# A change to a kernel

A Trainium2 kernel in Tile for eight cores. Each change is traced through the code before it is run; then its result is given, and at the end why.

## The inputs

From the reference program:

~~~python
D_MODEL = 1024
BATCH = 1
SEQ = 256
DEPTH = 1
GRID_W = 64
CTX_LEN = 256
D_MIX = D_MODEL
N_MIXERS = 4
W_GROUP = D_MIX // N_MIXERS
N_SUB = 4
D_SUB = W_GROUP // N_SUB
OFF_A_X = 0
OFF_A_G = W_GROUP
OFF_B = 2 * W_GROUP
OFF_C = 3 * W_GROUP
OFF_D = 4 * W_GROUP
D_IN = 6 * W_GROUP
RG_CONV = 4
RG_C = 8.0
POOL_WINDOWS = (2, 4, 8, 16)
CONF_KERNEL = 31
N_EXPERTS = 32
TOP_K = 4
D_FF = D_MODEL
SWIGLU_LIMIT = 7.0
SWIGLU_ALPHA = 1.702
MOE_BLOCK = 256
EPS = 1e-6
kernel_name = "hybrid_rglru_pool_fourier_conformer_moe_dit"
_first_inputs = setup_float32
_narrow_inputs = setup_float32
~~~

The reference program's inputs, by name, type and shape, before any split over the cores:

~~~text
x: bfloat16 [1, 256, 1024]
c: bfloat16 [1, 1024]
ctx: bfloat16 [1, 256, 1024]
c_ctx: bfloat16 [1024]
w_mod: bfloat16 [1, 1024, 6144]
b_mod: bfloat16 [1, 6144]
norm1_g: bfloat16 [1, 1024]
norm2_g: bfloat16 [1, 1024]
w_in: bfloat16 [1, 1024, 1536]
b_in: bfloat16 [1, 1536]
conv_a_w: bfloat16 [1, 2, 4, 256]
conv_a_b: bfloat16 [1, 2, 256]
w_rg_r: bfloat16 [1, 2, 4, 64, 64]
b_rg_r: bfloat16 [1, 2, 4, 64]
w_rg_i: bfloat16 [1, 2, 4, 64, 64]
b_rg_i: bfloat16 [1, 2, 4, 64]
rg_lambda: bfloat16 [1, 2, 256]
w_pool: bfloat16 [1, 4, 64, 64]
b_pool: bfloat16 [1, 4, 64]
pool_scale: bfloat16 [1, 256]
w_four: bfloat16 [1, 4, 64, 64]
b_four: bfloat16 [1, 4, 64]
conv_d_w: bfloat16 [1, 31, 256]
conv_d_b: bfloat16 [1, 256]
ln_d_g: bfloat16 [1, 256]
ln_d_b: bfloat16 [1, 256]
w_pw: bfloat16 [1, 256, 256]
b_pw: bfloat16 [1, 256]
w_out: bfloat16 [1, 1024, 1024]
b_out: bfloat16 [1, 1024]
w_router: bfloat16 [1, 1024, 32]
b_router: bfloat16 [1, 32]
w_gu: bfloat16 [1, 32, 1024, 2048]
b_gu: bfloat16 [1, 32, 2048]
w_down: bfloat16 [1, 32, 1024, 1024]
b_down: bfloat16 [1, 32, 1024]
final_norm_g: bfloat16 [1024]
~~~

## The kernel

This version passes the check below. Parts that the changes do not touch are left out, as marked.

~~~python
import numpy as np
import ml_dtypes
import concourse.bass as bass
import concourse.tile as tile
from concourse import mybir
from concourse.replica_groups import PhysicalAddress, get_dma_mask_from_physical, logical_to_physical_core_id
BF = mybir.dt.bfloat16
F32 = mybir.dt.float32
AF = mybir.ActivationFunctionType
ALU = mybir.AluOpType
AX = mybir.AxisListType
EPS = 1e-6
ALL8 = [list(range(8))]
C8 = ("core_a", "core_b", "hbm")
C4 = ("core_a", "core_b")
CAP = 64
def input_shard_spec():
    return {
        "w_mod": (None, None, C8),
        "b_mod": (None, C8),
        "conv_a_w": (None, None, None, C4),
        "conv_a_b": (None, None, C4),
        "w_rg_r": (None, None, C4, None, None),
        "b_rg_r": (None, None, C4, None),
        "w_rg_i": (None, None, C4, None, None),
        "b_rg_i": (None, None, C4, None),
        "rg_lambda": (None, None, C4),
        "w_pool": (None, C4, None, None),
        "b_pool": (None, C4, None),
        "pool_scale": (None, C4),
        "w_four": (None, C4, None, None),
        "b_four": (None, C4, None),
        "conv_d_w": (None, None, C4),
        "conv_d_b": (None, C4),
        "ln_d_g": (None, C4),
        "ln_d_b": (None, C4),
        "w_out": (None, None, C8),
        "b_out": (None, C8),
        "w_gu": (None, C8, None, None),
        "b_gu": (None, C8, None),
        "w_down": (None, C8, None, None),
        "b_down": (None, C8, None),
    }
def _pos():
    q = 256
    omega = 1.0 / (10000.0 ** (np.arange(q, dtype=np.float32) / q))
    t = np.arange(256)
    def emb(p):
        ang = p.astype(np.float32)[:, None] * omega[None, :].astype(np.float32)
        return np.concatenate([np.sin(ang), np.cos(ang)], -1)
    return np.concatenate([emb(t // 64), emb(t % 64)], -1).astype(np.float32)
def _bf(a):
    return np.ascontiguousarray(np.asarray(a, dtype=np.float32).astype(ml_dtypes.bfloat16))
def _tiles(a):
    n = a.shape[0] // 128
    return a.reshape(n, 128, -1).transpose(1, 0, 2)
def _consts():
    c = {}
    ps = _pos()
# ... lines 60 to 85 left out
    cc, sc = np.cos(a64) / 8.0, -np.sin(a64) / 8.0
    ident = np.eye(128)
    cent = np.concatenate([np.eye(64) - 1 / 64.0] * 2, 0)
    sel = np.zeros((128, 2, 32))
# ... lines 90 to 92 left out
    sel = sel.reshape(128, 64)
    c["cA"] = _bf(np.concatenate([ident, cent, np.concatenate([cc] * 2, 0), np.concatenate([sc] * 2, 0), sel, mk], 1))
    return c
def kernel(tc, ins, outs):
# ... lines 97 to 100 left out
    V, S, G, T, SP = nc.vector, nc.scalar, nc.gpsimd, nc.tensor, nc.sync
# ... lines 102 to 104 left out
    with tc.sbuf_pool(name="per", bufs=1) as per, tc.sbuf_pool(name="wts", bufs=28) as wts:
# ... lines 106 to 108 left out
        def pt(shape, dt, name, tag=None):
            kw = dict(tag=tag) if tag else {}
            return per.tile(shape, dt, name=name, **kw)
        def et(shape, dt, name, tag=None):
            kw = dict(tag=tag) if tag else {}
            return ear.tile(shape, dt, name=name, **kw)
        def lt_(shape, dt, name, tag=None):
            kw = dict(tag=tag) if tag else {}
            return late[0].tile(shape, dt, name=name, **kw)
        ms = tc.manual_schedule(engines={mybir.EngineType.Activation, mybir.EngineType.DVE, mybir.EngineType.PE})
        ms.__enter__()
        SYNC = mybir.DependencyInfo(mybir.DependencyClass.Sync, mybir.DependencyReason.DATA)
# ... lines 121 to 123 left out
        def wload(out, in_, free=False):
            d = SP.dma_start(out=out, in_=in_)
            if hold:
                tc.add_manual_dep(d.ins, hold.pop().ins.name, SYNC, reason="the exchange goes first")
            if len(flight) >= 3 and not free and not lgp_i:
                tc.add_manual_dep(d.ins, flight[-3].ins.name, SYNC, reason="bounded weight stream")
            if lgp_i:
                tc.add_manual_dep(d.ins, lgp_i[0].ins.name, SYNC, reason="the exchange goes first")
            flight.append(d)
        rows8 = lambda a: a.rearrange("(k p) -> k p", p=128)
        rowsC = pt([16, 128], BF, "rowsC")
        rowsN = pt([14, 128], BF, "rowsN")
# ... lines 136 to 142 left out
        S.dma_start(out=cA[:], in_=dram["cA"][:, :])
        S.dma_start(out=remb[:], in_=dram["remb"][:, :])
        S.dma_start(out=rowsC[0:8, :], in_=rows8(ins["c"][0, :]))
        S.dma_start(out=rowsC[8:16, :], in_=rows8(ins["c_ctx"][:]))
# ... lines 147 to 176 left out
        SP.dma_start(out=xb[:, 0, :], in_=xin[0])
        SP.dma_start(out=pos[0:64, :], in_=dram["pos"][:, :])
        SP.dma_start(out=xb[:, 1, :], in_=xin[1])
# ... lines 180 to 189 left out
        brow = pt([1, 64], BF, "brow")
        def load_win(i, g):
            return SP.dma_start(out=win[:, :, i, :], in_=wv[:, :, g, bass.ds(sub_s, 1), :].rearrange("p k o c -> p k (o c)"))
        gu_t, dn_t = {}, {}
        def wpiece(kind, e, i, g=0):
            if kind == "gu":
                src = ins["w_gu"][0, e].rearrange("(k p) (g f c) -> p k g f c", p=128, g=2, f=4)
                w = wts.tile([128, 8, 256], BF, name=f"gu{e}{i}{g}", tag="w")
# ... lines 198 to 201 left out
            elif e == 0 and i == 2:
                src = ins["w_down"][0, e].rearrange("(f p) n -> p f n", p=128)
                if g == 0:
                    dn_t[e, i] = wts.tile([128, 2, 1024], BF, name="dn02", tag="w")
                ns = (slice(0, 768), slice(768, 1024))[g]
                wload(dn_t[e, i][:, :, ns], src[:, 4:6, ns], free=(g == 0))
            elif e < 3:
                src = ins["w_down"][0, e].rearrange("(f p) n -> p f n", p=128)
                w = wts.tile([128, 2, 1024], BF, name=f"dn{e}{i}", tag="w")
                wload(w[:], src[:, 2 * i:2 * i + 2, :])
                dn_t[e, i] = w
            else:
                src = ins["w_down"][0, e].rearrange("(f p) n -> p f n", p=128)
                q, f0, f1 = PIECES[i]
                w = wts.tile([128, f1 - f0, 256], BF, name=f"dn{e}{i}", tag="w")
                wload(w[:], src[:, f0:f1, 256 * q:256 * q + 256])
                dn_t[e, i] = w
        PIECES = [(0, 0, 8), (1, 0, 8), (2, 0, 8), (3, 0, 4), (3, 4, 8)]
        GU = lambda e, fs: [("gu", e, i, g) for i in fs for g in range(2)]
        DN = lambda e: [("dn", e, i) for i in range(4)]
# ... lines 222 to 224 left out
        seq = iter(seq + GU(3, (1, 2, 3)) + [("dn", 3, i) for i in range(5)])
        def wnext(n=1):
            for _ in range(n):
                s = next(seq, None)
                if s is not None:
                    wpiece(*s)
# ... lines 231 to 234 left out
        load_win(5, 4)
        ident, cent = cA[:, 0:128], cA[:, 128:192]
        ccm, scm, sel = cA[0:64, 192:256], cA[0:64, 256:320], cA[:, 320:384].rearrange("p (n m) -> p n m", n=2)
        mk = cA[:, 384:386]
        onest, trit, iotat = pt([128, 128], BF, "ones"), pt([128, 128], BF, "tri"), pt([128, 128], BF, "iota")
        j64 = pt([128, 64], BF, "j64")
        ones, tri, iota = onest[:], trit[:], iotat[:]
        V.memset(ones, 1.0)
        V.memset(j64[:], 1.0 / 64)
        one1 = ones[0:1, 0:1]
        with tc.psum_pool(name="psum", bufs=2) as ps0:
            class _PS:
                def tile(self, shape, dt, name, tag, bufs=None):
                    tag = {"mm": "A", "mc": "B", "tr": "C"}.get(tag, tag)
                    return ps0.tile(shape, dt, name=name, tag=tag, bufs={"A": 4, "B": 2, "C": 2}[tag])
            ps = _PS()
            pdum = ps.tile([128, 512], F32, "pdum", "B")
            def warm(n, src):
                for _ in range(n):
                    T.matmul(pdum[:, 0:src.shape[-1]], lhsT=ident, rhs=src[:], start=True, stop=True)
            ssq = pt([128, 4], F32, "ssq")
            junk = et([128, 1024], BF, "junk")
# ... lines 257 to 260 left out
            pE = [ps.tile([128, 512], F32, name=f"pE{n}", tag="mm") for n in range(2)]
            def add_pos(n):
                V.tensor_add(xb[:, n, 512:1024], xb[:, n, 512:1024], pos[:])
                V.tensor_add(xb[:, n, 0:512], xb[:, n, 0:512], pE[n][:])
            def rstd(a):
                S.activation(rst[:, a:a + 2], ssq[:, a:a + 2], AF.Ln, scale=1.0 / 1024, bias=epsb[:])
                S.activation(rst[:, a:a + 2], rst[:, a:a + 2], AF.Exp, scale=-0.5)
            uT = [et([128, 8, 256], BF, f"xT{a}") for a in range(2)]
            def scale_t(a, n, src):
                V.tensor_scalar(src[:, n, :], src[:, n, :], rst[:, 2 * a + n:2 * a + n + 1], None, ALU.mult)
                pT = ps.tile([128, 8, 128], BF, name="pT", tag="tr")
                for k in range(8):
                    T.transpose(pT[:, k, :], src[:, n, 128 * k:128 * k + 128], ident)
                return pT
            def evac(a, n, pT, ev):
                ev(uT[a][:, :, 128 * n:128 * n + 128], pT[:])
            pA = ps.tile([128, 16], BF, name="pA", tag="mm")
# ... lines 278 to 302 left out
            pM = ps.tile([128, 6, 2], F32, name="pM", tag="mm")
            mod_i = {}
            def mod_mm(j):
                for k in range(8):
                    mod_i[j, k] = T.matmul(pM[:, j, :], lhsT=wmod[j // 2][:, k, 128 * (j % 2):128 * (j % 2) + 128], rhs=cT[:, :, k], start=(k == 0), stop=(k == 7))
            for j in range(4):
                mod_mm(j)
            pP = ps.tile([128, 22], BF, name="pP", tag="mm")
# ... lines 311 to 321 left out
            pT01 = ps.tile([128, 8, 128], BF, name="pT", tag="tr")
# ... lines 323 to 328 left out
            tc.add_manual_dep(held.ins, last_mod.ins.name, SYNC, reason="the exchange of the modulation goes first")
# ... lines 330 to 385 left out
            pQ = ps.tile([128, 24], BF, name="pQ", tag="mc")
# ... lines 387 to 409 left out
            for j in range(4):
                di = G.tensor_scalar(dga[:, j, :], ident, colA[:, j:j + 1], None, ALU.mult)
                tc.add_manual_dep(di.ins, sh1_i.ins.name, SYNC, reason="after the exchange of the modulation")
# ... lines 413 to 421 left out
            KO = (0, 1, 2, 3, 4, 7, 6, 5)
            for a in (0, 1):
                pX = ps.tile([128, 256], F32, name="pX", tag="mm")
# ... lines 425 to 440 left out
            pd2 = ps.tile([128, 256], F32, name="pd2", tag="mm")
# ... lines 442 to 445 left out
            pcv = ps.tile([128, 2, 256], F32, name="pcv", tag="mc")
            for j in range(4):
                mi = T.matmul(pcv[:], lhsT=dga[:, j, :], rhs=xa[:, :, 1 + j:257 + j], start=(j == 0), stop=(j == 3))
                for x1i in xa_i:
                    tc.add_manual_dep(mi.ins, x1i.ins.name, SYNC, reason="convolution input")
            xcb = pt([128, 512], BF, "xcb")
            S.activation(xcb[:], pcv[:].rearrange("p a t -> p (a t)"), AF.Identity, bias=colA[:, 4:5])
            pd1 = ps.tile([128, 256], F32, name="pd1", tag="mm")
            for k in range(8):
                T.matmul(pd1[:], lhsT=wsl(k, 5, 2), rhs=uT[0][:, k, :], start=(k == 0), stop=(k == 7))
            pr = ps.tile([128, 512], F32, name="pr", tag="mm")
            T.matmul(pr[:], lhsT=wrg[:, 0, :], rhs=xcb[:], start=True, stop=True)
            pi = ps.tile([128, 512], F32, name="pi", tag="mm")
# ... lines 459 to 471 left out
            pg = ps.tile([64, 256], F32, name="pg", tag="mc")
            for k in range(8):
                T.matmul(pg[:], lhsT=win[:, k, 2, :], rhs=uT[0][:, k, :], start=(k == 0), stop=(k == 7))
            pv = ps.tile([128, 256], F32, name="pv", tag="mm")
# ... lines 476 to 486 left out
            for d in (G.tensor_copy(dft[:, 1, 0::2], dft[:, 0, 0::2]), G.tensor_scalar(dft[:, 1, 1::2], dft[:, 0, 1::2], -1.0, None, ALU.mult)):
                tc.add_manual_dep(d.ins, gv_i.ins.name, SYNC, reason="the gelu goes first")
            V.scalar_tensor_tensor(ig[:], ig[:], 1.0, xcb[:], ALU.add, ALU.mult)
            pQe = ps.tile([128, 8], BF, name="pQe", tag="tr")
# ... lines 491 to 503 left out
            pbc = ps.tile([128, 2, 128], F32, name="pbc", tag="mm")
            vq = pt([128, 256], BF, "vq")
            S.activation(vq[64:128, :], pv[64:128, :], AF.Square)
            pq = ps.tile([128, 256], F32, name="pq", tag="mm")
# ... lines 508 to 530 left out
            pcw = ps.tile([64, 2, 64], F32, name="pcw", tag="tr")
            T.matmul(pcw[:, 0, :], lhsT=ccm, rhs=wpf[:, 1, :], start=True, stop=True)
            T.matmul(pcw[:, 1, :], lhsT=scm, rhs=wpf[:, 1, :], start=True, stop=True)
            pb = ps.tile([64, 256], F32, name="pb", tag="mc")
# ... lines 535 to 537 left out
            pc = ps.tile([64, 512], F32, name="pc", tag="mm")
# ... lines 539 to 549 left out
            py = ps.tile([128, 256], F32, name="py", tag="mm")
            T.matmul(py[64:128, :], lhsT=wpf[:, 0, :], rhs=pbs[:], start=True, stop=True)
            pyc = ps.tile([64, 256], F32, name="pyc", tag="mm")
# ... lines 553 to 561 left out
            pwT = ps.tile([128, 2, 256], BF, name="pwT", tag="tr")
# ... lines 563 to 567 left out
            pN = ps.tile([128, 10], BF, name="pN", tag="tr")
            T.transpose(pN[:], rowsM[:], ident[0:10, 0:10])
            warm(5, wdum)
            pwd = ps.tile([128, 4, 128], F32, name="pwd", tag="mm")
# ... lines 572 to 598 left out
            pbo = ps.tile([128, 1], F32, name="pbo", tag="mm")
# ... lines 600 to 606 left out
            pxs = ps.tile([128, 256], BF, name="pxs", tag="tr")
            for n in range(2):
                T.transpose(pxs[:, 128 * n:128 * n + 128], xs[:, n, :], ident)
            plp = ps.tile([32, 1], F32, name="plp", tag="tr")
# ... lines 611 to 621 left out
            py2 = ps.tile([128, 256], F32, name="py2", tag="mm")
# ... lines 623 to 630 left out
            plg = ps.tile([128, 2, 33], F32, name="plg", tag="mm")
            px2 = ps.tile([128, 2, 128], BF, name="px2", tag="tr")
# ... lines 633 to 645 left out
            pbg = ps.tile([128, 64], BF, name="pbg", tag="tr")
# ... lines 647 to 654 left out
            for hh in range(2):
                pg2 = ps.tile([128, 512], F32, name="pg2", tag="mm")
# ... lines 657 to 670 left out
            plc = ps.tile([128, 32], F32, name="plc", tag="tr")
            T.matmul(plc[:], lhsT=onef[0:32, 0:1].to_broadcast([32, 128]), rhs=lgd[:], start=True, stop=False)
            T.matmul(plc[:], lhsT=ones[0:1, :], rhs=br[:], start=False, stop=True)
            warm(6, x2p)
            rs2 = lt_([128, 2], F32, "rs2")
            S.activation(rs2[:], lg[:, :, 32], AF.Ln, scale=1.0 / 1024, bias=epsb[:])
            S.activation(rs2[:], rs2[:], AF.Exp, scale=-0.5)
            lt = lt_([128, 2, 32], F32, "lt")
            m8 = lt_([128, 2, 8], F32, "m8")
# ... lines 680 to 682 left out
            mkl = lt_([128, 2, 4], BF, "mkl")
            loc = lt_([128, 2, 3, 4], F32, "loc")
            x2r = lt_([128, 2, 8, 128], BF, "x2r", tag="L4c")
            x2v = x2a[:].rearrange("p r (n d) -> p n r d", n=2)
            e0 = pid_v * 4
            for n in range(2):
                V.scalar_tensor_tensor(lt[:, n, :], lg[:, n, 0:32], rs2[:, n:n + 1], plc[:], ALU.mult, ALU.add)
            for n in range(2):
                V.max(m8[:, n, :], lt[:, n, :])
            for n in range(2):
                V.tensor_scalar(mkl[:, n, :], lt[:, n, bass.ds(e0, 4)], m8[:, n, 3:4], None, ALU.is_ge)
            S.activation(x2r[:, 0, :, :], x2v[:, 0, :, :], AF.Copy, scale=rs2[:, 0:1])
            V.tensor_scalar(x2r[:, 1, :, :], x2v[:, 1, :, :], rs2[:, 1:2], None, ALU.mult)
            S.preload_act_table_set(SET0)
            ppos = ps.tile([128, 2, 4], F32, name="ppos", tag="tr")
            T.matmul(ppos[:, 0, :], lhsT=tri, rhs=mkl[:, 0, :], start=True, stop=True)
            T.matmul(ppos[:, 1, :], lhsT=tri, rhs=mkl[:, 1, :], start=True, stop=False)
            T.matmul(ppos[:, 1, :], lhsT=ones, rhs=mkl[:, 0, :], start=False, stop=True)
            posm = lt_([128, 2, 4], BF, "posm")
            V.scalar_tensor_tensor(posm[:], ppos[:], 1.0, mkl[:], ALU.add, ALU.mult)
            P = pt([128, 2, 4, CAP], BF, "P", tag="av")
            for a, b in ((0, 1), (1, 4)):
                V.tensor_tensor(P[:, :, a:b, :], iota[:, 0:CAP].unsqueeze(1).unsqueeze(1).to_broadcast([128, 2, b - a, CAP]), posm[:, :, a:b].unsqueeze(3).to_broadcast([128, 2, b - a, CAP]), ALU.is_equal)
            xe = lt_([128, 8, 4 * CAP], BF, "xe", tag="L8")
            zall = lt_([128, 8, 256], BF, "zall")
            act_cm = tc.sbuf_pool(name="act", bufs=2)
# ... lines 709 to 711 left out
            at_t, yb_t = {}, {}
            def gather_evac(k, lo, hi, src, dve):
                if dve:
                    V.tensor_scalar(xe[:, k, lo:hi], src, G2[:, k:k + 1], sh2[:, k:k + 1], ALU.mult, ALU.add)
                else:
                    S.activation(xe[:, k, lo:hi], src, AF.Identity, bias=sh2[:, k:k + 1], scale=G2[:, k:k + 1])
            for kk in range(2):
                pe = ps.tile([128, 4, CAP], F32, name="pe", tag="mm")
# ... lines 720 to 722 left out
                for k in range(4):
                    gather_evac(4 * kk + k, 0, CAP, pe[:, k, :], kk == 0)
            for hh in range(2):
                S.copy(g2r[:, 512 * hh:512 * hh + 512], pg2s[hh][:])
            bdg = pt([4, 1024], BF, "bdg", tag="dft")
            bdg_i = G.tensor_mul(bdg[:], bdn[:], g2r[0:4, :])
            def gate_up(e, fq):
                if fq == 0:
                    at_t[e] = actp.tile([128, 8, CAP], BF, name="at")
                at = at_t[e]
                pgu = pse.tile([128, 2, 2, CAP], F32, name="pgu", tag="B")
                for g in range(2):
                    w = gu_t[e, fq, g]
                    for f in range(2):
                        for k in range(8):
                            T.matmul(pgu[:, g, f, :], lhsT=w[:, k, 128 * f:128 * f + 128], rhs=xe[:, k, CAP * e:CAP * e + CAP], start=(k == 0), stop=(k == 7))
                bgb = lambda g: bgu[:, e, g, 2 * fq:2 * fq + 2].unsqueeze(2).to_broadcast([128, 2, CAP])
                gt = actp.tile([128, 2, CAP], F32, name="gt")
                up = actp.tile([128, 2, CAP], F32, name="up")
                sg2 = actp.tile([128, 2, CAP], F32, name="sg2")
                V.tensor_add(gt[:], pgu[:, 0, :, :], bgb(0))
                V.tensor_add(up[:], pgu[:, 1, :, :], bgb(1))
                V.tensor_single_scalar(gt[:], gt[:], 7.0, ALU.min)
                S.activation(sg2[:], gt[:], AF.Tanh, scale=0.851)
                V.tensor_scalar(up[:], up[:], -7.0, 7.0, ALU.max, ALU.min)
                V.scalar_tensor_tensor(up[:], up[:], 1.0, gt[:], ALU.add, ALU.mult)
                V.scalar_tensor_tensor(at[:, 2 * fq:2 * fq + 2, :], sg2[:], 1.0, up[:], ALU.add, ALU.mult)
            gate_up(0, 0)
            for k in range(8):
                pe = ps.tile([128, 3 * CAP], F32, name="pe", tag="mm")
                for n in range(2):
                    T.matmul(pe[:], lhsT=x2r[:, n, k, :], rhs=P[:, n, 1:4, :].rearrange("p e c -> p (e c)"), start=(n == 0), stop=(n == 1))
                gather_evac(k, CAP, 4 * CAP, pe[:], k % 2 == 0)
            V.tensor_scalar(nm[:], m8[:, :, 0], -1.0, None, ALU.mult)
            for n in range(2):
# ... lines 758 to 761 left out
            tc.add_manual_dep(zi.ins, bdg_i.ins.name, SYNC, reason="after the expert biases")
            XS = ((0, 1024), (1024, 1536), (1536, 2048))
            ysx = [ys4[:, a:b].rearrange("p (n d) -> p n d", n=2) for a, b in XS]
            yrx = [yr4[:, a:b].rearrange("p (n d) -> p n d", n=2) for a, b in XS]
            def down(e):
                yp = [pse.tile([CAP, 512], F32, name=f"yp{dh}", tag="C") for dh in range(2)]
                for f in range(8):
                    for dh in range(2):
                        T.matmul(yp[dh][:], lhsT=at_t[e][:, f, :], rhs=dn_t[e, f // 2][:, f % 2, 512 * dh:512 * dh + 512], start=(f == 0), stop=(f == 7))
                yb = actp.tile([CAP, 1024], BF, name="yb")
                for dh in range(2):
                    V.scalar_tensor_tensor(yb[:, 512 * dh:512 * dh + 512], yp[dh][:], gsl[:, e:e + 1], g2r[0:CAP, 512 * dh:512 * dh + 512], ALU.mult, ALU.mult)
                yb_t[e] = yb
            def combine(e):
                for n in range(2):
                    lh = PT[:, e, 128 * n:128 * n + 128]
                    T.matmul(acc[n][:], lhsT=lh, rhs=yb_t[e][:, 0:512], start=False, stop=False)
                    for q in (2, 3):
                        T.matmul(acc_cols(n, q), lhsT=lh, rhs=yb_t[e][:, 256 * q:256 * q + 256], start=False, stop=False)
            pair = pt([128, 4, 32], F32, "pair")
            pr32 = pt([128, 32], F32, "pr32")
            V.tensor_reduce(pr32[:], ident.rearrange("p (a c) -> p c a", a=4), AX.X, ALU.add)
            V.tensor_copy(pair[:], pr32[:].unsqueeze(1).to_broadcast([128, 4, 32]))
            for n in range(2):
                V.scalar_tensor_tensor(ex[:, n, :], lt[:, n, :], m8[:, n, 3:4], ex[:, n, :], ALU.is_ge, ALU.mult, accum_out=ss[:, n:n + 1])
            V.reciprocal(ss[:], ss[:])
            for n in range(2):
                V.tensor_scalar(loc[:, n, 1, :], ex[:, n, bass.ds(e0, 4)], ss[:, n:n + 1], None, ALU.mult)
            glb = lt_([128, 2, 4], BF, "glb")
            V.tensor_copy(glb[:], loc[:, :, 1, :])
            hl = lt_([128, 2, 4, 2], BF, "hl")
            V.tensor_scalar(hl[:, :, :, 0], loc[:, :, 1, :], 0.5, None, ALU.mult)
            V.scalar_tensor_tensor(hl[:, :, :, 1], loc[:, :, 1, :], 0.5, hl[:, :, :, 0], ALU.mult, ALU.subtract)
            mka = lt_([128, 2, 32], BF, "mka")
            for n in range(2):
                V.tensor_scalar(mka[:, n, :], lt[:, n, :], m8[:, n, 3:4], None, ALU.is_ge)
            gate_up(0, 1)
            PT = pt([CAP, 4, 256], BF, "PT", tag="hs")
            GT = lt_([4, 256], BF, "GT")
            for n in range(2):
                ptt = ps.tile([CAP, 4, 128], BF, name="ptt", tag="tr")
                for e in range(4):
                    T.transpose(ptt[:, e, :], P[:, n, e, :], ident)
                S.copy(PT[:, :, 128 * n:128 * n + 128], ptt[:])
            gate_up(0, 2)
            pfg = ps.tile([128, 256], F32, name="pfg", tag="mm")
            T.matmul(pfg[:], lhsT=remb[:, 512:768:2], rhs=fg4[:], start=True, stop=True)
            fg = pt([128, 256], BF, "fg")
            S.copy(fg[:], pfg[:])
            pgs = ps.tile([CAP, 4, 2], F32, name="pgs", tag="mm")
            for e in range(4):
                for n in range(2):
                    T.matmul(pgs[:, e, :], lhsT=P[:, n, e, :], rhs=hl[:, n, e, :], start=(n == 0), stop=(n == 1))
            gsl = lt_([CAP, 4], F32, "gsl")
            V.tensor_reduce(gsl[:], pgs[:], AX.X, ALU.add)
            pct = ps.tile([128, 32], F32, name="pct", tag="mm")
            for n in range(2):
                T.matmul(pct[:], lhsT=ones, rhs=mka[:, n, :], start=(n == 0), stop=(n == 1))
            cnt = lt_([128, 1], F32, "cnt")
            cnti = lt_([128, 5], mybir.dt.int32, "cnti")
            V.tensor_reduce(cnt[:], pct[:], AX.X, ALU.max)
            V.tensor_copy(cnti[:, 0:1], cnt[:])
            V.tensor_copy(cnti[:, 1:5], pct[:, bass.ds(e0, 4)])
            selx = lt_([128, 2, 32], BF, "selx")
            V.memset(selx[:], 0.0)
            for n in range(2):
                V.tensor_copy(selx[:, n, n::2], ident[:, bass.ds(pid_v * 16, 16)])
            pgt = ps.tile([4, 2, 128], BF, name="pgt", tag="mm")
            for n in range(2):
                T.transpose(pgt[:, n, :], glb[:, n, :], ident)
            S.copy(GT[:], pgt[:].rearrange("e n t -> e (n t)"))
            gate_up(0, 3)
            acc.extend(pse.tile([128, 512], F32, name=f"acc{i}", tag="A") for i in range(4))
            def acc_cols(n, q):
                return acc[n][:, 256 * q:256 * q + 256] if q < 2 else acc[q][:, 256 * n:256 * n + 256]
            for e in range(1, 4):
# ... lines 838 to 840 left out
                else:
                    for n in range(2):
                        T.matmul(acc[n][:], lhsT=GT[:, 128 * n:128 * n + 128], rhs=bdg[:, 0:512], start=True, stop=False)
                        for q in (2, 3):
                            T.matmul(acc_cols(n, q), lhsT=GT[:, 128 * n:128 * n + 128], rhs=bdg[:, 256 * q:256 * q + 256], start=(n == 0), stop=False)
                down(e - 1)
                for fq in range(1, 4):
                    gate_up(e, fq)
            combine(2)
            S.preload_act_table_set(SET6)
            yb = actp.tile([CAP, 1024], BF, name="yb")
            cc_cm = tc.collective(replica_groups=ALL8, shared_outs=[yr4[:], zall[:]], sems=4)
            cc = cc_cm.__enter__()
            if True:
                yq = [None] * 4
                def last_down(i):
                    q, f0, f1 = PIECES[i]
                    if f0 == 0:
                        yq[q] = pse.tile([CAP, 256], F32, name="yq", tag="C")
                    for f in range(f0, f1):
                        T.matmul(yq[q][:], lhsT=at_t[3][:, f, :], rhs=dn_t[3, i][:, f - f0, :], start=(f == 0), stop=(f == 7))
                    if f1 == 8:
                        qs = slice(256 * q, 256 * q + 256)
                        V.scalar_tensor_tensor(yb[:, qs], yq[q][:], gsl[:, 3:4], g2r[0:CAP, qs], ALU.mult, ALU.mult)
                def last_combine(q):
                    for n in range(2):
                        T.matmul(acc_cols(n, q), lhsT=PT[:, 3, 128 * n:128 * n + 128], rhs=yb[:, 256 * q:256 * q + 256], start=False, stop=(q == 1 or q > 1 and n == 1))
                def send(x):
                    if x == 0:
                        S.copy(ysx[x][:, 0, :], acc[0][:])
                        V.tensor_copy(ysx[x][:, 1, :], acc[1][:])
                    else:
                        S.copy(ysx[x], acc[x + 1][:].rearrange("p (n d) -> p n d", n=2))
                    return cc.remote_dma_broadcast_einops(yrx[x].rearrange("p n d -> p (n d)"), ysx[x].rearrange("p n d -> p (n d)"), remote_sem=cc.sems[x], rearrange="R (S a) f -> S (R a) f")
                last_down(0)
# ... lines 876 to 880 left out
                pz = pse.tile([128, 256], F32, name="pz", tag="B")
                for dq in range(4):
                    for n in range(2):
                        T.matmul(pz[32 * dq:32 * dq + 32, :], lhsT=selx[:, n, :], rhs=x2a[:, 2 * dq:2 * dq + 2, 128 * n:128 * n + 128], start=(n == 0), stop=False, tile_position=(0, 32 * dq))
                last_down(3)
                last_combine(2)
# ... lines 887 to 890 left out
                for x in range(3):
                    cc.wait_inc(cc.sems[x], inc, acquire=[yrx[x]])
            def to_rank0(c, sem, rows):
                for arm in tc.SwitchCoreId([mybir.EngineType.Pool]):
                    first = arm.logical - arm.logical % 8
                    phys = [logical_to_physical_core_id(first + r, arm.node_id_4) for r in range(8)]
                    masks = [get_dma_mask_from_physical(f, phys[0]) for f in phys]
                    me = arm.logical % 8
                    dst = PhysicalAddress.from_phys(phys[0], node_id=arm.node_id_4)
                    c.remote_dma(zall[:, me, :], rows[:], remote_sem=sem, pid=dst.pnc, routing_id=dst.rid, dma_engine_mask=masks[me])
                    if me == 0:
                        c.wait_inc(sem, sum(bin(m).count("1") for m in masks), acquire=[zall[:]])
            for dq in range(4):
                for n in range(2):
                    yr = yrx[0][:, n, 256 * dq:256 * dq + 256] if dq < 2 else yrx[dq - 1][:, n, :]
                    T.matmul(pz[32 * dq:32 * dq + 32, :], lhsT=sel[:, n, :], rhs=yr, start=False, stop=(n == 1), tile_position=(0, 32 * dq))
            zq = lt_([128, 256], F32, "zq", tag="x2q")
            zs = lt_([128, 1], F32, "zs")
            S.activation(zq[:], pz[:], AF.Square, accum_out=zs[:])
            pzs = pse.tile([128, 1], F32, name="pzs", tag="C")
            T.matmul(pzs[:], lhsT=pair[:].rearrange("p a c -> p (a c)"), rhs=zs[:], start=True, stop=True)
            zf = lt_([128, 256], F32, "zf")
            V.tensor_mul(zf[:], pz[:], fg[:])
            zr = lt_([128, 1], F32, "zr")
            S.activation(zr[:], pzs[:], AF.Ln, scale=1.0 / 1024, bias=epsb[:])
            S.activation(zr[:], zr[:], AF.Exp, scale=-0.5)
            zo = lt_([128, 256], BF, "zo")
            V.tensor_scalar(zo[:], zf[:], zr[:], None, ALU.mult)
            to_rank0(cc, cc.sems[3], zo)
            cc_cm.__exit__(None, None, None)
            ov = out[0].rearrange("(r m) (q d) -> q m r d", m=32, q=4)
            for q in range(4):
                eng = (SP, S)[q % 2]
                eng.dma_start(out=ov[q], in_=zall[32 * q:32 * q + 32, :, :])
            ms.__exit__(None, None, None)
            count = nc.values_load(cnti[0:1, 0:1], min_val=0, max_val=256)
            with tc.If(count > CAP):
                big = lambda shape, dt, name: wts.tile(shape, dt, name=name, tag="w")
                x2d = big([128, 2, 8, 128], BF, "x2d")
                hT = big([128, 8, 256], BF, "hT")
                for n in range(2):
                    V.tensor_scalar(x2d[:, n, :, :], x2v[:, n, :, :], rs2[:, n:n + 1], None, ALU.mult)
                for k in range(8):
                    ph = ps.tile([128, 256], F32, name="ph", tag="mm")
                    for n in range(2):
                        T.matmul(ph[:, 128 * n:128 * n + 128], lhsT=x2d[:, n, k, :], rhs=ident, start=True, stop=True)
                    V.tensor_scalar(hT[:, k, :], ph[:], G2[:, k:k + 1], sh2[:, k:k + 1], ALU.mult, ALU.add)
                gh = big([128, 2, 4], F32, "gh")
                V.tensor_scalar(gh[:], posm[:], float(CAP), 0.5, ALU.is_gt, ALU.mult)
                V.tensor_mul(gh[:], gh[:], loc[:, :, 1, :])
                accd = [big([128, 1024], F32, f"accd{n}") for n in range(2)]
                for n in range(2):
                    V.memset(accd[n][:], 0.0)
                for e in range(4):
                    mine = nc.values_load(cnti[0:1, 1 + e:2 + e], min_val=0, max_val=256)
                    with tc.If(mine > CAP):
                        gsrc = ins["w_gu"][0, e].rearrange("(k p) (g f c) -> p k g f c", p=128, g=2, f=4)
                        dsrc = ins["w_down"][0, e].rearrange("(f p) n -> p f n", p=128)
                        ad = big([128, 8, 256], BF, "ad")
                        for fq in range(4):
                            wg = [big([128, 8, 256], BF, f"wg{g}") for g in range(2)]
                            for g in range(2):
                                SP.dma_start(out=wg[g][:], in_=gsrc[:, :, g, fq, :])
                            for f in range(2):
                                pd = ps.tile([128, 2, 256], F32, name="pd", tag="mc")
                                for g in range(2):
                                    for k in range(8):
                                        T.matmul(pd[:, g, :], lhsT=wg[g][:, k, 128 * f:128 * f + 128], rhs=hT[:, k, :], start=(k == 0), stop=(k == 7))
                                gud = big([128, 3, 256], F32, "gud")
                                j = 2 * fq + f
                                V.tensor_scalar(gud[:, 0, :], pd[:, 0, :], bgu[:, e, 0, j:j + 1], 7.0, ALU.add, ALU.min)
                                V.tensor_scalar(gud[:, 1, :], pd[:, 1, :], bgu[:, e, 1, j:j + 1], 7.0, ALU.add, ALU.min)
                                V.tensor_scalar(gud[:, 1, :], gud[:, 1, :], -7.0, 1.0, ALU.max, ALU.add)
                                S.activation(gud[:, 2, :], gud[:, 0, :], AF.Tanh, scale=0.851)
                                V.tensor_mul(gud[:, 1, :], gud[:, 1, :], gud[:, 0, :])
                                V.scalar_tensor_tensor(ad[:, j, :], gud[:, 2, :], 1.0, gud[:, 1, :], ALU.add, ALU.mult)
                        wd = [big([128, 2, 1024], BF, f"wd{i}") for i in range(4)]
                        for i in range(4):
                            SP.dma_start(out=wd[i][:], in_=dsrc[:, 2 * i:2 * i + 2, :])
                        for n in range(2):
                            for dh in range(2):
                                ds_ = slice(512 * dh, 512 * dh + 512)
                                pyd = ps.tile([128, 512], F32, name="pyd", tag="mm")
                                for f in range(8):
                                    T.matmul(pyd[:], lhsT=ad[:, f, 128 * n:128 * n + 128], rhs=wd[f // 2][:, f % 2, ds_], start=(f == 0), stop=(f == 7))
                                td = big([128, 512], F32, "td")
                                V.scalar_tensor_tensor(td[:], pyd[:], gh[:, n, e:e + 1], g2r[:, ds_], ALU.mult, ALU.mult)
                                V.tensor_add(accd[n][:, ds_], accd[n][:, ds_], td[:])
                ysd = big([128, 2, 1024], BF, "ysd")
                yrd = big([128, 2, 1024], BF, "yrd")
                for n in range(2):
                    V.tensor_copy(ysd[:, n, :], accd[n][:])
                with tc.collective(replica_groups=ALL8, shared_outs=[yrd[:], zall[:]], sems=2) as cd:
                    inc = cd.remote_dma_broadcast_einops(yrd[:].rearrange("p n d -> p (n d)"), ysd[:].rearrange("p n d -> p (n d)"), remote_sem=cd.sems[0], rearrange="R (S a) f -> S (R a) f")
                    cd.wait_inc(cd.sems[0], inc, acquire=[yrd[:]])
                    pzd = ps.tile([128, 256], F32, name="pzd", tag="mc")
                    for dq in range(4):
                        o = pzd[32 * dq:32 * dq + 32, :]
                        for n in range(2):
                            T.matmul(o, lhsT=selx[:, n, :], rhs=x2a[:, 2 * dq:2 * dq + 2, 128 * n:128 * n + 128], start=(n == 0), stop=False, tile_position=(0, 32 * dq))
                        for n in range(2):
                            yr = yrx[0][:, n, 256 * dq:256 * dq + 256] if dq < 2 else yrx[dq - 1][:, n, :]
                            T.matmul(o, lhsT=sel[:, n, :], rhs=yr, start=False, stop=False, tile_position=(0, 32 * dq))
                        for n in range(2):
                            T.matmul(o, lhsT=sel[:, n, :], rhs=yrd[:, n, 256 * dq:256 * dq + 256], start=False, stop=(n == 1), tile_position=(0, 32 * dq))
                    zqd = big([128, 256], F32, "zqd")
                    zsd = big([128, 2], F32, "zsd")
                    zod = big([128, 256], BF, "zod")
                    S.activation(zqd[:], pzd[:], AF.Square, accum_out=zsd[:, 0:1])
                    pzt = ps.tile([128, 1], F32, name="pzt", tag="tr")
                    T.matmul(pzt[:], lhsT=pair[:].rearrange("p a c -> p (a c)"), rhs=zsd[:, 0:1], start=True, stop=True)
                    S.activation(zsd[:, 1:2], pzt[:], AF.Ln, scale=1.0 / 1024, bias=epsb[:])
                    S.activation(zsd[:, 1:2], zsd[:, 1:2], AF.Exp, scale=-0.5)
                    V.scalar_tensor_tensor(zod[:], pzd[:], zsd[:, 1:2], fg[:], ALU.mult, ALU.mult)
                    to_rank0(cd, cd.sems[1], zod)
                for q in range(4):
                    eng = (SP, S)[q % 2]
                    eng.dma_start(out=ov[q], in_=zall[32 * q:32 * q + 32, :, :])
            act_cm.__exit__(None, None, None)
        late_cm.__exit__(None, None, None)
~~~

## The check

Each version is built for the chip and then run in the instruction-level simulator with its race detector on. The run must end, and the outputs must be finite and agree with the reference within bounds. A version can fail by a data race, a semaphore race, a deadlock, NaN or inf, wrong values, a read of memory that it has not written, or a refusal by the build. The simulator fills memory that was never written with NaN and refuses most reads of bytes that still belong to an earlier tile. Tile gives a tile its slot at its first write; tiles of one tag take their slots in the order in which the code first writes them, while other ready work may be reordered; a deadlock over slots is found when the kernel is built. The race detector takes semaphore waits and drains, with what follows from them, as order. Queue order serves between TensorE's matmuls and transposes, except in the row-tile case below; on another engine it does not order a compute instruction's write after an earlier compute instruction's read, whatever the distance. It also counts as data races, when nothing orders them, two engines on one PSUM bank and 32-partition quadrant, reads included; two matmuls from different row tiles of one tiling mode into one bank and quadrant; and two Pool instructions in which different Q7 cores both read or both write the same 16 partitions, the cores being counted from each operand's start partition. A wait on an engine's compute instruction covers its earlier compute instructions. Most reads of SBUF or PSUM bytes last written under another tensor's name are refused, padding included.

## Change 1, to the kernel above

~~~diff
--- before.py
+++ after.py
@@ -14,6 +14,7 @@
 C8 = ("core_a", "core_b", "hbm")
 C4 = ("core_a", "core_b")
 CAP = 64
+OVF = 64
 def input_shard_spec():
     return {
         "w_mod": (None, None, C8),
@@ -926,60 +927,89 @@
             count = nc.values_load(cnti[0:1, 0:1], min_val=0, max_val=256)
             with tc.If(count > CAP):
                 big = lambda shape, dt, name: wts.tile(shape, dt, name=name, tag="w")
+                zro = big([128, 512], BF, "zro")
+                V.memset(zro[:], 0.0)
+                accd = [ps.tile([128, 512], F32, name=f"accd{i}", tag="A") for i in range(4)]
+                for i in range(4):
+                    T.matmul(accd[i][:], lhsT=ident, rhs=zro[:], start=True, stop=False)
+                wg = [[big([128, 8, 256], BF, f"wg{fq}{g}") for g in range(2)] for fq in range(4)]
+                wd = [big([128, 2, 1024], BF, f"wd{i}") for i in range(4)]
                 x2d = big([128, 2, 8, 128], BF, "x2d")
-                hT = big([128, 8, 256], BF, "hT")
-                for n in range(2):
-                    V.tensor_scalar(x2d[:, n, :, :], x2v[:, n, :, :], rs2[:, n:n + 1], None, ALU.mult)
-                for k in range(8):
-                    ph = ps.tile([128, 256], F32, name="ph", tag="mm")
-                    for n in range(2):
-                        T.matmul(ph[:, 128 * n:128 * n + 128], lhsT=x2d[:, n, k, :], rhs=ident, start=True, stop=True)
-                    V.tensor_scalar(hT[:, k, :], ph[:], G2[:, k:k + 1], sh2[:, k:k + 1], ALU.mult, ALU.add)
-                gh = big([128, 2, 4], F32, "gh")
-                V.tensor_scalar(gh[:], posm[:], float(CAP), 0.5, ALU.is_gt, ALU.mult)
-                V.tensor_mul(gh[:], gh[:], loc[:, :, 1, :])
-                accd = [big([128, 1024], F32, f"accd{n}") for n in range(2)]
-                for n in range(2):
-                    V.memset(accd[n][:], 0.0)
+                guds = [big([128, 3, 2, OVF], F32, f"gud{i}") for i in range(2)]
+                Pd = big([128, 2, OVF], BF, "Pd")
+                xd = big([128, 8, OVF], BF, "xd")
+                ad = big([128, 8, OVF], BF, "ad")
+                PTd = big([OVF, 2, 128], BF, "PTd")
+                yd = big([OVF, 1024], BF, "yd")
+                small = big([128, 16], F32, "small")
+                pso = small[:, 0:8].rearrange("p (n e) -> p n e", n=2)
+                gsd = small[0:OVF, 8:9]
+                zsd = small[:, 9:11]
                 for e in range(4):
                     mine = nc.values_load(cnti[0:1, 1 + e:2 + e], min_val=0, max_val=256)
                     with tc.If(mine > CAP):
                         gsrc = ins["w_gu"][0, e].rearrange("(k p) (g f c) -> p k g f c", p=128, g=2, f=4)
                         dsrc = ins["w_down"][0, e].rearrange("(f p) n -> p f n", p=128)
-                        ad = big([128, 8, 256], BF, "ad")
                         for fq in range(4):
-                            wg = [big([128, 8, 256], BF, f"wg{g}") for g in range(2)]
                             for g in range(2):
-                                SP.dma_start(out=wg[g][:], in_=gsrc[:, :, g, fq, :])
-                            for f in range(2):
-                                pd = ps.tile([128, 2, 256], F32, name="pd", tag="mc")
-                                for g in range(2):
-                                    for k in range(8):
-                                        T.matmul(pd[:, g, :], lhsT=wg[g][:, k, 128 * f:128 * f + 128], rhs=hT[:, k, :], start=(k == 0), stop=(k == 7))
-                                gud = big([128, 3, 256], F32, "gud")
-                                j = 2 * fq + f
-                                V.tensor_scalar(gud[:, 0, :], pd[:, 0, :], bgu[:, e, 0, j:j + 1], 7.0, ALU.add, ALU.min)
-                                V.tensor_scalar(gud[:, 1, :], pd[:, 1, :], bgu[:, e, 1, j:j + 1], 7.0, ALU.add, ALU.min)
-                                V.tensor_scalar(gud[:, 1, :], gud[:, 1, :], -7.0, 1.0, ALU.max, ALU.add)
-                                S.activation(gud[:, 2, :], gud[:, 0, :], AF.Tanh, scale=0.851)
-                                V.tensor_mul(gud[:, 1, :], gud[:, 1, :], gud[:, 0, :])
-                                V.scalar_tensor_tensor(ad[:, j, :], gud[:, 2, :], 1.0, gud[:, 1, :], ALU.add, ALU.mult)
-                        wd = [big([128, 2, 1024], BF, f"wd{i}") for i in range(4)]
+                                SP.dma_start(out=wg[fq][g][:], in_=gsrc[:, :, g, fq, :])
                         for i in range(4):
                             SP.dma_start(out=wd[i][:], in_=dsrc[:, 2 * i:2 * i + 2, :])
-                        for n in range(2):
+                        V.tensor_scalar(x2d[:, 0, :, :], x2v[:, 0, :, :], rs2[:, 0:1], None, ALU.mult)
+                        S.activation(x2d[:, 1, :, :], x2v[:, 1, :, :], AF.Copy, scale=rs2[:, 1:2])
+                        def more(off):
+                            V.tensor_scalar(pso, posm[:], float(-off), None, ALU.add)
+                            for n in range(2):
+                                V.tensor_scalar(Pd[:, n, :], iota[:, 0:OVF], pso[:, n, e:e + 1], None, ALU.is_equal)
+                            ped = ps.tile([128, 8, OVF], F32, name="ped", tag="mc")
+                            for k in range(8):
+                                for n in range(2):
+                                    T.matmul(ped[:, k, :], lhsT=x2d[:, n, k, :], rhs=Pd[:, n, :], start=(n == 0), stop=(n == 1))
+                            for k in range(8):
+                                V.tensor_scalar(xd[:, k, :], ped[:, k, :], G2[:, k:k + 1], sh2[:, k:k + 1], ALU.mult, ALU.add)
+                            ptd = ps.tile([OVF, 2, 128], BF, name="ptd", tag="tr")
+                            pgd = ps.tile([OVF, 2], F32, name="pgd", tag="tr")
+                            for n in range(2):
+                                T.transpose(ptd[:, n, :], Pd[:, n, :], ident)
+                            for n in range(2):
+                                T.matmul(pgd[:], lhsT=Pd[:, n, :], rhs=hl[:, n, e, :], start=(n == 0), stop=(n == 1))
+                            S.copy(PTd[:], ptd[:])
+                            V.tensor_reduce(gsd, pgd[:], AX.X, ALU.add)
+                            for fq in range(4):
+                                pd = ps.tile([128, 2, 2, OVF], F32, name="pd", tag="mc")
+                                for g in range(2):
+                                    for f in range(2):
+                                        for k in range(8):
+                                            T.matmul(pd[:, g, f, :], lhsT=wg[fq][g][:, k, 128 * f:128 * f + 128], rhs=xd[:, k, :], start=(k == 0), stop=(k == 7))
+                                gud = guds[fq % 2]
+                                bgb = lambda g: bgu[:, e, g, 2 * fq:2 * fq + 2].unsqueeze(2).to_broadcast([128, 2, OVF])
+                                for g in range(2):
+                                    V.tensor_add(gud[:, g, :, :], pd[:, g, :, :], bgb(g))
+                                V.tensor_single_scalar(gud[:, 0, :, :], gud[:, 0, :, :], 7.0, ALU.min)
+                                S.activation(gud[:, 2, :, :], gud[:, 0, :, :], AF.Tanh, scale=0.851)
+                                V.tensor_scalar(gud[:, 1, :, :], gud[:, 1, :, :], -7.0, 7.0, ALU.max, ALU.min)
+                                V.scalar_tensor_tensor(gud[:, 1, :, :], gud[:, 1, :, :], 1.0, gud[:, 0, :, :], ALU.add, ALU.mult)
+                                V.scalar_tensor_tensor(ad[:, 2 * fq:2 * fq + 2, :], gud[:, 2, :, :], 1.0, gud[:, 1, :, :], ALU.add, ALU.mult)
+                            pyd = [ps.tile([OVF, 512], F32, name=f"pyd{dh}", tag="tr") for dh in range(2)]
+                            for f in range(8):
+                                for dh in range(2):
+                                    T.matmul(pyd[dh][:], lhsT=ad[:, f, :], rhs=wd[f // 2][:, f % 2, 512 * dh:512 * dh + 512], start=(f == 0), stop=(f == 7))
                             for dh in range(2):
                                 ds_ = slice(512 * dh, 512 * dh + 512)
-                                pyd = ps.tile([128, 512], F32, name="pyd", tag="mm")
-                                for f in range(8):
-                                    T.matmul(pyd[:], lhsT=ad[:, f, 128 * n:128 * n + 128], rhs=wd[f // 2][:, f % 2, ds_], start=(f == 0), stop=(f == 7))
-                                td = big([128, 512], F32, "td")
-                                V.scalar_tensor_tensor(td[:], pyd[:], gh[:, n, e:e + 1], g2r[:, ds_], ALU.mult, ALU.mult)
-                                V.tensor_add(accd[n][:, ds_], accd[n][:, ds_], td[:])
+                                V.scalar_tensor_tensor(yd[:, ds_], pyd[dh][:], gsd, g2r[0:OVF, ds_], ALU.mult, ALU.mult)
+                                for n in range(2):
+                                    T.matmul(accd[2 * n + dh][:], lhsT=PTd[:, n, :], rhs=yd[:, ds_], start=False, stop=False)
+                        more(CAP)
+                        for off in range(CAP + OVF, 256, OVF):
+                            with tc.If(mine > off):
+                                more(off)
+                for i in range(4):
+                    T.matmul(accd[i][:], lhsT=ident, rhs=zro[:], start=False, stop=True)
                 ysd = big([128, 2, 1024], BF, "ysd")
                 yrd = big([128, 2, 1024], BF, "yrd")
                 for n in range(2):
-                    V.tensor_copy(ysd[:, n, :], accd[n][:])
+                    V.tensor_copy(ysd[:, n, 0:512], accd[2 * n][:])
+                    S.copy(ysd[:, n, 512:1024], accd[2 * n + 1][:])
                 with tc.collective(replica_groups=ALL8, shared_outs=[yrd[:], zall[:]], sems=2) as cd:
                     inc = cd.remote_dma_broadcast_einops(yrd[:].rearrange("p n d -> p (n d)"), ysd[:].rearrange("p n d -> p (n d)"), remote_sem=cd.sems[0], rearrange="R (S a) f -> S (R a) f")
                     cd.wait_inc(cd.sems[0], inc, acquire=[yrd[:]])
@@ -993,10 +1023,8 @@
                             T.matmul(o, lhsT=sel[:, n, :], rhs=yr, start=False, stop=False, tile_position=(0, 32 * dq))
                         for n in range(2):
                             T.matmul(o, lhsT=sel[:, n, :], rhs=yrd[:, n, 256 * dq:256 * dq + 256], start=False, stop=(n == 1), tile_position=(0, 32 * dq))
-                    zqd = big([128, 256], F32, "zqd")
-                    zsd = big([128, 2], F32, "zsd")
                     zod = big([128, 256], BF, "zod")
-                    S.activation(zqd[:], pzd[:], AF.Square, accum_out=zsd[:, 0:1])
+                    S.activation(guds[0][:].rearrange("p a f c -> p (a f c)")[:, 0:256], pzd[:], AF.Square, accum_out=zsd[:, 0:1])
                     pzt = ps.tile([128, 1], F32, name="pzt", tag="tr")
                     T.matmul(pzt[:], lhsT=pair[:].rearrange("p a c -> p (a c)"), rhs=zsd[:, 0:1], start=True, stop=True)
                     S.activation(zsd[:, 1:2], pzt[:], AF.Ln, scale=1.0 / 1024, bias=epsb[:])
~~~

### Trace

1. The diff, hunk by hunk.
 - `OVF = 64` is a new constant.
 - The head of the overflow block adds `zro`, four `accd` PSUM tiles of tag "A", and, around the unchanged `x2d`, `big` tiles for `wg` (8), `wd` (4), `guds` (2), `Pd`, `xd`, `ad`, `PTd`, `yd` and `small`. `hT`, `ph`, `gh` and the SBUF `accd` go.
 - Inside `tc.If(mine > CAP)`: twelve weight DMAs, `x2d`, then `more(off)`, which uses "mc" tiles `ped` and `pd`, and "tr" tiles `ptd`, `pgd` and `pyd`.
 - Further nested Ifs follow for off = 128 and 192.
 - After the expert loop, closing matmuls run and `ysd` is evacuated by V and S.
 - `zqd` and `zsd` are replaced by `guds[0]` and `small[:, 9:11]`.

2. Slots of tag "w". Do the long-lived tiles exceed 28? The count is 1 + 8 + 4 + 1 + 2 + 5 + 1 = 22, then `ysd`, `yrd` and `zod` make 25. The largest is 8·256·2 = 4096 B, the size of the existing weights; `guds` take 3·2·64·4 = 1536 B and `zro` 1024 B. The slots do not grow, and no tile of this block has to reuse another's slot. Earlier weights had their last reads in `gate_up`, `down` and `last_down`, so their releases depend on nothing in this block.

3. PSUM slots. `_PS.tile` maps "A" to itself with 4 bufs. The four `accd` tiles, 512·4 = 2048 B each, fill all of "A". Does anything later in the block want "A"? `ph` and the old "mm" `pyd` are removed; `pzd` is "mc" and `pzt` is "tr". Nothing waits for a fifth "A" slot. The earlier `acc` tiles had their last reads in `send`. Where `pse` is made is among the left-out lines.
 "B": `ped` (8·64·4 = 2048 B, one bank) followed by four `pd` (1024 B), each read by V and freed. "C": `ptd` and `pgd`, then the two `pyd`. `S.copy(PTd[:], ptd[:])` and `V.tensor_reduce(gsd, ...)` need only those banks, so both slots come free before `pyd`. No cycle.

4. Accumulation bits. The Trainium skill's PSUM page says `first_mm` clears the bits of the whole bank over the quadrants written. Could a start inside `more` wipe an open sum? `ped` runs n = 0, 1 for k = 0 and only then starts k = 1; closed groups lose bits but not data. `pd` likewise closes each (g, f) group after eight k. `pyd[0]` and `pyd[1]` interleave over f, but in separate banks. `accd[i]` are open through the expert loop, each alone in its bank, with one start on zeros. If no expert is taken, the closing matmul adds 0 to 0 and `ysd` is zero, not unwritten.

5. Row tiles. `accd` receives K = 128 matmuls (`ident`, `zro`) and K = 64 ones (`PTd`, `yd`, both at partition 0). The counted conflict needs different row tiles of one tiling mode. The K = 64 ones all sit at row 0, and K = 128 is the full array; only one row tile of each mode is used.

6. Selection indices. Old `gh` took tokens with `posm > CAP`, and `P` matched `iota[:, 0:CAP]` with `posm`; for those to partition the tokens, `iota[:, 0:64]` must hold 1..64. Its fill is in left-out lines. First trip, off = 64: `pso = posm - 64`, so 65..128 become 1..64. Off = 128 gives 129..192; the last trip, off = 192, gives 193..256. `range(128, 256, 64)` is exactly 128 and 192, so 256 tokens are covered. An unchosen token has posm 0, and pso is -64, -128 or -192: no match. `posm` in BF is exact through 256, and `pso` is F32.

7. Gates. `hl` holds bf16(0.5·g) and the remainder, so the sum in `gsd` is 0.5·g, matching old `gh`'s 0.5 and the `tanh + 1` form. An unused slot c has an all-zero column in `Pd`: `xd` equals `sh2`, finite, and `gsd` is 0, so `yd` is 0. The biases stay in the main path through `GT` and `bdg`, as the old block also added none.

8. Shapes. `ped[:, k, :]` is x2d (128 tokens × 128) transposed times Pd (128 × 64): [128, 64]. `ptd[:, n, :]` is [64, 128] BF, a BF transpose with even runs. `pgd` is [64, 2]. `pd[:, g, f, :]` is [128, 64]. `pyd` has M = 64, N = 512. `accd[2n + dh]` takes lhsT [64, 128] and rhs [64, 512]; `ysd[:, n, 0:512]` from `accd[2n]` and the rest from `accd[2n + 1]` agree. Every V instruction has at most one tensor from PSUM, and Pool gets none.

9. Bank sharing. Can S and V meet in one bank? `ptd` is read by S, `pgd` by V, in different slots. V reads `accd` 0 and 2, S reads 1 and 3. `ped`, `pd` and `pyd` are evacuated by V alone. T against a reader is ordered by Tile.

10. Rewriting on V. `pso` is rewritten in the next `more`. Between them V read `ped`, which waited on T, which waited on the `Pd` writes that follow the `pso` reads: ordered. `gsd`: the new `pgd` takes a slot freed only after the `yd` instructions read `pyd`, the same instructions that read `gsd`. `guds[0]` at fq = 2: with V and S in written order, V at fq = 1 waited on S's Tanh, and that Tanh waited on a V instruction behind the last reads of fq = 0. Under another order Tile's own tracking adds the wait.

11. Tiles first written in a branch. `wg`, `wd`, `small` and `guds` are first written inside expert 0's If and used in later ones. If expert 0 is skipped, does expert 1 read foreign bytes? No: every branch rewrites all twelve weights, `x2d`, `Pd` and the rest before reading; `small[:, 9:10]` is written by the Square before `pzt` reads it, and `guds[0][0:256]` of 384 is only written there. Could a skipped first write lose the wait for the slot's old reader? The old weights were all read by T before the last `send`, the closing matmuls of `pz` and `zo`; `zq` and `zr` on S and `zo` on V come after that chain, and SP's `ov` DMAs read `zall` behind the collective. How Tile treats a slot claimed in a branch not taken is not printed, so some risk remains.

12. Branch agreement between cores. `count` is the maximum over all 32 experts, from `mka`, so all cores take the outer If together. `mine` may differ per core, but no collective lies in its branches. `yrd` stays in `shared_outs`, and its wait and `inc` are unchanged.

13. Lifetimes of moved reads. `posm`, `hl` and `loc` are `lt_` tiles with their own tags; `iota` is a `pt` tile. No printed line reuses them. `x2a`, `G2`, `sh2`, `g2r` and `bgu` were read in the old block already.

14. Weighing. No printed line yields a fault: slots total 25 of 28, banks 8, and indices, gates and bits agree. The riskiest new access is the weight DMA into tiles claimed in a conditional block and reused by later blocks; it is closed by the rewrite in each branch and the chain through `zall`, save for builder behaviour not shown. The forecast is a pass.

Verdict before the run: it passes the check (chance of passing: 75 in 100).

### Result

The version passed the check.

## Why change 1 passed

A near version deadlocked:

~~~text
concourse.bass_interp.DeadlockException: Deadlock detected!
Tile wg00_2508 (needed by I-2507, BassTileConditionalBlock from kernel.py::937) is waiting for a slot of tag 'w' of pool 'wts' (bufs=28); only 1 of that tag's slots is held (by zro_2483), but this control-flow block can't start until as many are free as its body uses.
If the tiles on a line above must be live at the same time, raise bufs= for their tag or give some of them another tag.
Core 0, ins I-3244, BassTileConditionalBlock from kernel.py::937 deadlocked waiting for instruction I-2977, InstMatmult from kernel.py::993 to start in instruction I-3244
[cut]
~~~

From that version to this one (the hunks that bear on the fault; 2 others are left out):

~~~diff
--- before.py
+++ after.py
@@ -933,4 +933,17 @@
                 for i in range(4):
                     T.matmul(accd[i][:], lhsT=ident, rhs=zro[:], start=True, stop=False)
+                wg = [[big([128, 8, 256], BF, f"wg{fq}{g}") for g in range(2)] for fq in range(4)]
+                wd = [big([128, 2, 1024], BF, f"wd{i}") for i in range(4)]
+                x2d = big([128, 2, 8, 128], BF, "x2d")
+                guds = [big([128, 3, 2, OVF], F32, f"gud{i}") for i in range(2)]
+                Pd = big([128, 2, OVF], BF, "Pd")
+                xd = big([128, 8, OVF], BF, "xd")
+                ad = big([128, 8, OVF], BF, "ad")
+                PTd = big([OVF, 2, 128], BF, "PTd")
+                yd = big([OVF, 1024], BF, "yd")
+                small = big([128, 16], F32, "small")
+                pso = small[:, 0:8].rearrange("p (n e) -> p n e", n=2)
+                gsd = small[0:OVF, 8:9]
+                zsd = small[:, 9:11]
                 for e in range(4):
                     mine = nc.values_load(cnti[0:1, 1 + e:2 + e], min_val=0, max_val=256)
@@ -938,6 +951,4 @@
                         gsrc = ins["w_gu"][0, e].rearrange("(k p) (g f c) -> p k g f c", p=128, g=2, f=4)
                         dsrc = ins["w_down"][0, e].rearrange("(f p) n -> p f n", p=128)
-                        wg = [[big([128, 8, 256], BF, f"wg{fq}{g}") for g in range(2)] for fq in range(4)]
-                        wd = [big([128, 2, 1024], BF, f"wd{i}") for i in range(4)]
                         for fq in range(4):
                             for g in range(2):
@@ -945,31 +956,24 @@
                         for i in range(4):
                             SP.dma_start(out=wd[i][:], in_=dsrc[:, 2 * i:2 * i + 2, :])
-                        x2d = big([128, 2, 8, 128], BF, "x2d")
                         V.tensor_scalar(x2d[:, 0, :, :], x2v[:, 0, :, :], rs2[:, 0:1], None, ALU.mult)
                         S.activation(x2d[:, 1, :, :], x2v[:, 1, :, :], AF.Copy, scale=rs2[:, 1:2])
                         def more(off):
-                            pso = big([128, 2, 4], F32, "pso")
-                            V.tensor_scalar(pso[:], posm[:], float(-off), None, ALU.add)
-                            Pd = big([128, 2, OVF], BF, "Pd")
+                            V.tensor_scalar(pso, posm[:], float(-off), None, ALU.add)
                             for n in range(2):
                                 V.tensor_scalar(Pd[:, n, :], iota[:, 0:OVF], pso[:, n, e:e + 1], None, ALU.is_equal)
-                            ped = ps.tile([128, 8, OVF], F32, name="ped", tag="mm")
+                            ped = ps.tile([128, 8, OVF], F32, name="ped", tag="mc")
                             for k in range(8):
                                 for n in range(2):
                                     T.matmul(ped[:, k, :], lhsT=x2d[:, n, k, :], rhs=Pd[:, n, :], start=(n == 0), stop=(n == 1))
-                            xd = big([128, 8, OVF], BF, "xd")
                             for k in range(8):
                                 V.tensor_scalar(xd[:, k, :], ped[:, k, :], G2[:, k:k + 1], sh2[:, k:k + 1], ALU.mult, ALU.add)
                             ptd = ps.tile([OVF, 2, 128], BF, name="ptd", tag="tr")
-                            pgd = ps.tile([OVF, 2], F32, name="pgd", tag="mm")
+                            pgd = ps.tile([OVF, 2], F32, name="pgd", tag="tr")
                             for n in range(2):
                                 T.transpose(ptd[:, n, :], Pd[:, n, :], ident)
                             for n in range(2):
                                 T.matmul(pgd[:], lhsT=Pd[:, n, :], rhs=hl[:, n, e, :], start=(n == 0), stop=(n == 1))
-                            PTd = big([OVF, 2, 128], BF, "PTd")
                             S.copy(PTd[:], ptd[:])
-                            gsd = big([OVF, 1], F32, "gsd")
-                            V.tensor_reduce(gsd[:], pgd[:], AX.X, ALU.add)
-                            ad = big([128, 8, OVF], BF, "ad")
+                            V.tensor_reduce(gsd, pgd[:], AX.X, ALU.add)
                             for fq in range(4):
                                 pd = ps.tile([128, 2, 2, OVF], F32, name="pd", tag="mc")
@@ -978,5 +982,5 @@
                                         for k in range(8):
                                             T.matmul(pd[:, g, f, :], lhsT=wg[fq][g][:, k, 128 * f:128 * f + 128], rhs=xd[:, k, :], start=(k == 0), stop=(k == 7))
-                                gud = big([128, 3, 2, OVF], F32, "gud")
+                                gud = guds[fq % 2]
                                 bgb = lambda g: bgu[:, e, g, 2 * fq:2 * fq + 2].unsqueeze(2).to_broadcast([128, 2, OVF])
                                 for g in range(2):
@@ -987,6 +991,5 @@
                                 V.scalar_tensor_tensor(gud[:, 1, :, :], gud[:, 1, :, :], 1.0, gud[:, 0, :, :], ALU.add, ALU.mult)
                                 V.scalar_tensor_tensor(ad[:, 2 * fq:2 * fq + 2, :], gud[:, 2, :, :], 1.0, gud[:, 1, :, :], ALU.add, ALU.mult)
-                            yd = big([OVF, 1024], BF, "yd")
-                            pyd = [ps.tile([OVF, 512], F32, name=f"pyd{dh}", tag="mm") for dh in range(2)]
+                            pyd = [ps.tile([OVF, 512], F32, name=f"pyd{dh}", tag="tr") for dh in range(2)]
                             for f in range(8):
                                 for dh in range(2):
~~~

The easiest place to break was slot supply for the inner `with tc.If(mine > CAP)` block. The message states the rule: the block "can't start until as many are free as its body uses". `zro` holds one of 28 slots until the closing matmuls after the expert loop, so 27 are available.

In the near version each expert body made 13 tiles (8 `wg`, 4 `wd`, `x2d`), and `more` made 11 per call over three calls: 46 tiles, several of one name. The body's slot figure is not printed; the refusal with one slot held implies it exceeds 27.

The count of tiles made is not that figure: the original body made 25 beside the live `hT`, `gh` and two `accd`, 29 in all, and passed.

Here `wg = [[big(...` through `small` stand before `for e in range(4)`, and `gud = guds[fq % 2]` rotates two. The 21 tiles serve all experts and calls; with `zro` 22, and with `ysd`, `yrd`, `zod` 25.

A second cause was likely present too. `ped`, `pgd` and `pyd` were "mm", which maps to "A", whose four slots the open `accd` hold. I-2977 is a `pyd` matmul by its place in the code, but the message names no PSUM tag. The change moves them to "mc" and "tr".

On a chip. No chip run of this version is shown, and a pass in the simulator leaves that open.

The trace in hindsight. The forecast was right. Steps 2 and 3 decided it: 22 then 25 slots of 28, and no fifth "A" slot wanted. Neither states the block's up-front demand, which the near run shows.

One false step. Step 7: "The biases stay in the main path through `GT` and `bdg`, as the old block also added none". That holds only for the down biases; old and new blocks both add `bgu`.

Step 6 rested on the left-out fill of `iota`, and step 3 left open where `pse` is made. The result settles that the build accepts tiles first written in a conditional block and reused in later ones; it does not settle step 11's doubt about a slot claimed in a branch not taken. Whether the checked inputs made `count > CAP`, so that the block executed, is not printed; its arithmetic and skipped-branch behaviour are therefore not shown to have run.

To carry over. When work moves into a Tile conditional block, check the slots its body needs per tag against those free while outer tiles stay live. Tiles created once outside and reused, and PSUM tags not held by open accumulators, kept this case buildable.
